# A change to a kernel

A Trainium2 kernel in raw Bass. Each change is traced through the code before it is run; then its result is given, and at the end why.

## The inputs

From the reference program:

~~~python
D_MODEL = 1024
BATCH = 1
SEQ = 256
DEPTH = 1
MEM_LEN = 256
HEAD_DIM = 128
ATTN_HEADS = 6
ATTN_KV_HEADS = 2
ATTN_GROUP = ATTN_HEADS // ATTN_KV_HEADS
WINDOW = 128
BLOCK = 128
ROPE_DIM = HEAD_DIM // 4
ROPE_THETA = 500000.0
LRU_WIDTH = 768
LRU_BLOCKS = 6
LRU_BLOCK_W = LRU_WIDTH // LRU_BLOCKS
CONV_WIDTH = 4
CONV_LEFT = CONV_WIDTH // 2
LRU_C = 8.0
MEM_HEADS = 4
N_BRANCH = 3
PEER_HEADS = 8
PEER_KEYS = 128
PEER_EXPERTS = PEER_KEYS * PEER_KEYS
PEER_QDIM = 256
PEER_HALF = PEER_QDIM // 2
PEER_TOPK = 16
PEER_CHUNK = 128
EPS = 1e-6
NEG_INF = -1e30
ATTN_Q_W = ATTN_HEADS * HEAD_DIM
ATTN_KV_W = ATTN_KV_HEADS * HEAD_DIM
MEM_Q_W = MEM_HEADS * HEAD_DIM
GATE_W = N_BRANCH * D_MODEL
IN_W = ATTN_Q_W + 2 * ATTN_KV_W + 2 * LRU_WIDTH + MEM_Q_W + GATE_W
DEPTH_2 = 2
N_MIXERS = 2
D_FF = 4 * D_MODEL
RMS_EPS = 1e-6
NEG_INF_2 = -1e30
GDN_HEADS = D_MODEL // 128
GDN_DK = 128
GDN_DV = 128
GDN_CONV = 5
GDN_CHUNK = 64
GDN_QKV = GDN_HEADS * (2 * GDN_DK + GDN_DV)
def setup_inputs(seed=0):
    out = dict(first_inputs(seed))
    for name, value in second_inputs(seed + 1).items():
        if name != "x":
            out[name + "_2"] = value
    return out
def setup_inputs(seed=0):
    import zlib
    import numpy as np
    out = dict(_drawn_inputs(seed))
    spreads = {}
    factors = {'g_mix': 2.789,
     'g_mem': 7.456,
     'gate_b': 6.191,
     'attn_sink': 64.0,
     'lru_br': 8.0,
     'lru_bi': 6.516,
     'norm_mix_2': 3.122,
     'norm_final_2': 23.495,
     'rel_bias_2': 50.368,
     'gdn_norm_w_2': 16.45,
     'g_ffn': 8.0,
     'norm_mlp_2': 8.0,
     'dswa_w_in_2': 2.858,
     'dswa_w_out_2': 2.842}
    for name, (base, spread) in spreads.items():
        noise = np.random.default_rng([zlib.crc32(name.encode()), seed]).standard_normal(out[name].shape)
        drawn = base * np.exp(spread * noise) if base else spread * noise
        out[name] = __import__('jax').numpy.asarray(drawn.astype(out[name].dtype))
    for name, factor in factors.items():
        out[name] = (out[name] * factor).astype(out[name].dtype)
    return out
~~~

## The kernel

This version passes the check below. Parts that the changes do not touch are left out, as marked.

~~~python
from contextlib import ExitStack
import numpy as np
import concourse.bass as bass
from concourse import mybir
F32 = mybir.dt.float32
I32 = mybir.dt.int32
U32 = mybir.dt.uint32
F32R = mybir.dt.float32r
ALU = mybir.AluOpType
ACT = mybir.ActivationFunctionType
AX = mybir.AxisListType
P = 128
S = 256
TT = S // P
D = 1024
KC = D // P
RING = 4
UNIT = 2048
# ... lines 19 to 27 left out
PEER_H, TOPK, KEYS = 8, 16, 128
GDN_H = 8
# ... lines 30 to 94 left out
    before = (i[:, None] <= i[None, :]).astype(np.float32)
# ... lines 96 to 113 left out
        self.sem, self.n, self.turn = sem, 0, 0
# ... lines 115 to 120 left out
        self.start, self.each, self.turn = self.n, each, i * each
    def leave(self, turns):
        assert self.n - self.start == self.each, (self.n - self.start, self.each)
        self.n, self.turn = self.start + turns * self.each, 0
# ... lines 125 to 139 left out
    def __init__(self, k, at=0):
        self.k, self.at = k, at
# ... lines 142 to 145 left out
def halves(ap):
    return ap.rearrange("p (a b) -> p a b", a=2)
# ... lines 148 to 161 left out
def stream(k, sp, until):
    until = min(until, UNITS)
    u = k.issued
    def load(slot, unit):
        sp.dma_start(k.ring[:, slot, :], k.weights[bass.ds(unit, 1), :, :].rearrange("a p n -> p (a n)"))\
          .then_inc(k.w_loaded[slot], 16)
# ... lines 168 to 186 left out
def loaded(k, pe, u, turn=0):
    pe.wait_ge(k.w_loaded[u % RING], 16 * (u // RING + 1) + turn * 16)
def slot(k, u):
    return k.ring[:, u % RING, :].rearrange("p (c n) -> p c n", c=8)
def unit_T(k, pe, u, srcT, out, turn=0):
    loaded(k, pe, u, turn)
    w = slot(k, u)
    for nb in range(2):
        for c in range(8):
            last = pe.matmul(out[:, nb * S:(nb + 1) * S], w[:, c, nb * P:(nb + 1) * P], srcT[:, c, :],
                             start=(c == 0), stop=(c == 7))
    last.then_inc(k.unit_done, 1)
def unit_N(k, pe, u, srcT, out, turn=0, first=True, final=True):
    loaded(k, pe, u, turn)
    w = slot(k, u)
    for tt in range(TT):
        for c in range(8):
            last = pe.matmul(out[tt], srcT[:, c, tt * P:(tt + 1) * P], w[:, c, :],
                             start=(first and c == 0), stop=(final and c == 7))
# ... lines 206 to 214 stand in the diff
    dve.wait_ge(k.hi_ready, turn + (u - k.whole_units + 1))
    dve.tensor_tensor(k.ring_lo[:, u % RING, :], k.ring[:, u % RING, :], plain(k.w_hi[:, u % 2, :]), ALU.subtract).then_inc(k.lo_ready, 1)
def unit_parts(k, u):
    return [ap.rearrange("p (c n) -> p c n", c=8) for ap in (k.w_hi[:, u % 2, :], k.ring_lo[:, u % RING, :])]
def split_ready(k, pe, u, n, turn=0):
# ... lines 220 to 225 left out
    for tt in range(TT):
# ... lines 227 to 233 left out
def unit_T_split(k, pe, u, h_hi, h_lo, out, turn=0):
    hi, lo = unit_parts(k, u)
    for nb in range(2):
# ... lines 237 to 243 left out
def unit_T_wide(k, pe, u, h_hi, h_both, banks, turn=0):
    hi, lo = unit_parts(k, u)
    split_ready(k, pe, u, 0, turn)
    for nb in range(2):
# ... lines 248 to 255 left out
class Seam:
# ... lines 257 to 259 left out
        self.at = 4 * n
        self.rest_at = 4 * (n - k.queries)
        self.steps = 2 * (n - k.doubles)
        at = 48 + 8 * (n % 2)
# ... lines 264 to 273 left out
    def round_hi(self, act, j):
        act.wait_ge(self.k.x_turned, self.at + j + 1)
        for c in range(2):
            n = 2 * j + c
            last = act.activation(self.k.hT_hi[:, n, :], self.k.ps[self.banks[j]][:, c * S:(c + 1) * S], ACT.Copy,
                                  scale=self.gcol[:, n:n + 1])
# ... lines 280 to 291 left out
        for tt in range(TT):
# ... lines 293 to 302 left out
    def unit(self, pe, u, out, early):
# ... lines 304 to 328 left out
        part(2, range(early, 4)).then_inc(k.unit_done, 1)
class QuerySeam(Seam):
# ... lines 331 to 337 left out
    def copy(self, act, j):
        act.wait_ge(self.k.x_turned, self.at + j + 1)
        for c in range(2):
            n = 2 * j + c
            last = act.activation(self.k.hT[:, n, :], self.k.ps[self.banks[j]][:, c * S:(c + 1) * S], ACT.Copy,
                                  scale=self.gcol[:, n:n + 1])
# ... lines 344 to 346 left out
        for tt in range(TT):
# ... lines 348 to 350 left out
class DoubleSeam(Seam):
    def __init__(self, k, gcol, banks):
# ... lines 353 to 355 left out
        self.x_sums, self.w_sums, self.mean, self.inner, self.both, self.product = (
            k.small[:, 4 * n:4 * n + 4] for n in range(6))
        self.roots, self.spare = k.small[:, 24:28], k.small[:, 28:29]
        self.one = carve(k, 8 * D, TT, P)
        (self.weighed, self.x_squared, self.w_squared, self.factor_ready, self.root_ready, self.one_ready) = (
            ctx_sem(k, "double_" + n) for n in ("weighed", "x_squared", "w_squared", "factor", "root", "one"))
    def squares(self, act, dh, tt):
        at, n = slice(dh * 512, (dh + 1) * 512), 2 * dh + tt
# ... lines 364 to 370 left out
    def factors(self, dve, own):
        raw, m, e, both = self.inner[:, 0:2], self.mean[:, 0:2], self.product[:, 0:2], self.both
# ... lines 373 to 387 left out
        dve.reciprocal(both[:, 2:4], e).then_inc(self.factor_ready, 1)
        dve.wait_ge(self.root_ready, 1)
        for tt in range(TT):
            last = dve.tensor_scalar(self.one[:, tt, :], self.k.ident, self.roots[:, 2 + tt:3 + tt], None, ALU.mult)
        last.then_inc(self.one_ready, 1)
    def take_root(self, act):
        act.wait_ge(self.factor_ready, 1)
        act.activation(self.roots, self.both, ACT.Sqrt).then_inc(self.root_ready, 1)
    def normed(self, dve):
        for tt in range(TT):
# ... lines 398 to 410 left out
class LastNorm:
# ... lines 412 to 416 left out
        self.added, self.at = k.x_added, 4 * k.seams
# ... lines 418 to 426 left out
        at = slice(half * 512, (half + 1) * 512)
# ... lines 428 to 445 left out
    def scale_right(self, act, tt):
        act.wait_ge(self.root_ready, self.steps_at + tt + 1)
        act.activation(self.k.x[:, tt, 512:D], self.w[:, tt, 512:D], ACT.Copy,
                       scale=self.root[:, tt:tt + 1]).then_inc(self.scaled, 1)
    def store(self, sp):
        for tt in range(TT):
# ... lines 452 to 455 left out
    for tt in range(TT):
# ... lines 457 to 466 left out
def ctx_sem(k, name):
    return k.stack.enter_context(k.nc.semaphore(name))
def col(k, name, n=1, at=0):
    return k.cols[:, COL[name] + at:COL[name] + at + n]
# ... lines 471 to 501 left out
def done_mark(k, pe, sem):
    pe.matmul(k.ps[7][0:1, 511:512], k.ident[:, 0:1], k.ident[:, 0:1], start=True, stop=True).then_inc(sem, 1)
# ... lines 504 to 517 left out
    m.free = lay.at
    start = 2 * FF // P * S
    at = -(-m.free // P) * P - start
# ... lines 521 to 527 left out
def projections(k):
    m, ps, U = k.mix, k.ps, FIRST
# ... lines 530 to 549 left out
    parts = [
# ... lines 551 to 560 left out
    with k.nc.Block() as block:
# ... lines 562 to 572 left out
        def _(pe):
# ... lines 574 to 605 left out
            for name, units, turned, src, _ in parts:
                for n in range(units):
                    bank = acc[use % 2]
# ... lines 609 to 625 left out
        def _(act):
# ... lines 627 to 638 left out
            def high(n):
# ... lines 640 to 642 left out
                for j in range(4):
                    act.wait_ge(k.turned, 4 * n + j + 1)
                    for i in range(2):
                        last = act.activation(dst[0][:, 2 * j + i, :], turn_ps[j][:, i * S:(i + 1) * S], ACT.Copy,
                                              scale=g[:, 2 * j + i:2 * j + i + 1])
# ... lines 648 to 654 left out
            for name, units, _, _, dst in parts:
                for n in range(units):
# ... lines 657 to 660 left out
                    act.activation(dst(n), halves(acc[use % 2][:, :]), func).then_inc(acc_out, 1)
# ... lines 662 to 669 left out
                    if use == 9:
                        act.wait_ge(lam_abs, 1)
                        act.activation(soft[1], soft[0], ACT.Exp, scale=-1.0).then_inc(lam_exp, 1)
                    use += 1
        @block.vector
        def _(dve):
            def rows(n):
                dve.wait_ge(k.squares, TT * (n + 1))
                own.up(dve.tensor_scalar(st[n][:, 2:4], st[n][:, 0:2], 1.0 / D, EPS, ALU.mult, ALU.add))
                own.settle(dve)
                dve.reciprocal(st[n][:, 4:6], st[n][:, 2:4]).then_inc(k.mean_ready, 1)
                dve.wait_ge(k.root_ready, n + 1)
                for tt in range(TT):
                    dve.tensor_scalar(scaled_rows[n][:, tt, :], opened[n][0][:, tt, :], st[n][:, 6 + tt:7 + tt], None,
                                      ALU.mult).then_inc(k.scaled, 1)
            def low(n):
# ... lines 686 to 696 left out
            def angles():
# ... lines 698 to 704 left out
                both = range(2)
# ... lines 706 to 779 left out
def attention(k):
    m, ps, U = k.mix, k.ps, FIRST
# ... lines 782 to 809 left out
    with k.nc.Block() as block:
# ... lines 811 to 884 left out
        def _(act):
# ... lines 886 to 895 left out
            def gate_tanh(n):
                act.wait_ge(k.unit_done, gate_place(n) + 1)
                for b in range(2):
                    act.activation(k.gatesT[:, 2 * n + b, :], acc[n % 2][:, b * S:(b + 1) * S], ACT.Tanh,
                                   scale=0.5, bias=k.half_b[:, 2 * n + b:2 * n + b + 1]).then_inc(gate_out, 1)
# ... lines 901 to 1069 left out
def flat(ap):
    return ap.rearrange("p h s -> p (h s)")
def merge(k, seam):
    ps, U = k.ps, FIRST
# ... lines 1074 to 1091 left out
    with k.nc.Block() as block:
# ... lines 1093 to 1096 left out
        def _(pe):
# ... lines 1098 to 1112 left out
            for nb in range(8):
# ... lines 1114 to 1118 left out
                parts = (("hi", branch_hi), ("lo", branch_hi), ("hi", lambda c: branch_lo[:, c, :]))
                def part_of(n, b):
                    lo, end = chunks[b]
                    bank = ps[2 * (nb % 2) + b // 2][:, (b % 2) * S:(b % 2 + 1) * S]
# ... lines 1123 to 1153 left out
            for n in range(1, 4):
                bank = out_bank[n]
# ... lines 1156 to 1222 left out
GROUPS = S // GROUP_T
# ... lines 1224 to 1233 left out
def peer(k, begin, seam):
    ps, U = k.ps, FIRST
    F, Q = U["peer"], U["peer_q"]
# ... lines 1237 to 1245 left out
    top = lay.take(TT, PEER_H, TOPK)
# ... lines 1247 to 1269 left out
    before = k.whole_units
# ... lines 1271 to 1274 left out
    bank = [ps[2 + g % 6] for g in range(GROUPS)]
# ... lines 1276 to 1393 left out
    def scalar(act):
# ... lines 1395 to 1399 left out
        for h in range(PEER_H + 1):
# ... lines 1401 to 1403 left out
            if h >= 1:
                act.wait_ge(score_mm, h)
                for tt in range(TT):
                    last = act.activation(sc[:, h - 1, tt].rearrange("p q k -> p (q k)"),
                                          ps[2 + (h - 1) % 2][:, tt * S:(tt + 1) * S], ACT.Copy,
                                          scale=begin.roots[:, tt:tt + 1])
# ... lines 1410 to 1429 left out
        for j in range(EARLY_R):
# ... lines 1431 to 1434 left out
            if j == 2:
                act.activation(flat(k.hT), flat(scaled), ACT.Copy).then_inc(scaled_here, 1)
# ... lines 1437 to 1439 left out
        act.activation(slotsT[:, 0:2, :], halves(ps[4][:, :]), ACT.Copy).then_inc(slots_ready, 1)
# ... lines 1441 to 1471 left out
    def vector(dve):
        low_done = [0]
        def low():
# ... lines 1475 to 1493 left out
        def factor():
# ... lines 1495 to 1506 left out
        dve.tensor_tensor(scaled, k.hT[:, :, :], over(begin.spread, KC), ALU.mult).then_inc(query_scaled, 1)
        for h in range(PEER_H):
            if h == 1:
                dve.wait_ge(k.rounded_out, k.rounds + 1)
                dve.wait_ge(k.x_saved, 16)
                dve.tensor_tensor(k.x_r[:, :], flat(scaled), plain(flat(k.hT_hi)), ALU.subtract).then_inc(h_split, 1)
# ... lines 1513 to 1530 left out
        first = top[:, :, :, 0:1].to_broadcast([P, TT, PEER_H, TOPK])
        dve.tensor_tensor(shifted, top, first, ALU.subtract).then_inc(shift_ready, 1)
# ... lines 1533 to 1539 left out
        parts = index_f.rearrange("p t (h q) a -> p t h q a", q=2)
# ... lines 1541 to 1631 left out
def gdn_layout(k):
    g = k.gdn = Kernel()
    lay = Layout(k, 0)
    H = GDN_H
    g.qkvT = lay.take(3 * H, S)
    g.zT = lay.take(H, S)
    g.A = lay.take(H, 4, P)
# ... lines 1639 to 1650 left out
    SYS = 4 * H
# ... lines 1652 to 1663 left out
    g.product = spare[:, 0:2 * P]
def gdn_project(k, seam):
    g, ps, U, H = k.gdn, k.ps, FIRST, GDN_H
# ... lines 1667 to 1684 left out
    (ab_here, ab_mm, gdn_raw, conv_ready, silu_done, square_ready, norm_mm, inv_ready, inv_root, spread_inv,
     inv_used, pick_ready, dt_abs, dt_exp, ab_act, ab_round, ab_split, cum_here, sums_mm, sums_ready, sums_exp,
     g_turned, rows_round, zeros_set, picks_made, rates_ready, inv_clear, inv_halves, first_z_out) = (ctx_sem(k, n) for n in names)
    g.scaled, g.evacuated, g.first_z_out, g.cleared = inv_used, gdn_raw, first_z_out, zeros_set
    SYS = 4 * H
# ... lines 1690 to 1696 left out
    def silu(act, n):
        act.wait_ge(conv_ready, n + 1)
        pair = flat(g.qkvT[:, 2 * n:2 * n + 2, :])
        act.activation(pair, pair, ACT.Silu).then_inc(silu_done, 1)
        if n < 8:
            act.wait_ge(silu_done, n + 1)
            if n >= 2:
                act.wait_ge(norm_mm, n - 1)
            act.activation(flat(square[:, n % 2]), pair, ACT.Square).then_inc(square_ready, 1)
# ... lines 1706 to 1715 left out
    g.silu, g.silu_done, g.conv_side, g.conv_sides = silu, silu_done, conv_side, sides
# ... lines 1717 to 1733 left out
    def tensor(pe):
# ... lines 1735 to 1773 left out
        for n in range(10):
# ... lines 1775 to 1781 left out
            if n == 7:
                pe.wait_ge(sums_ready, 1)
                pe.transpose(turned_G, g.G.rearrange("p s h -> p (s h)"), k.ident).then_inc(g_turned, 1)
# ... lines 1785 to 1792 left out
    def scalar(act):
# ... lines 1794 to 1804 left out
        for n in range(12):
# ... lines 1806 to 1809 left out
            for b in range(2):
                act.activation(g.qkvT[:, 2 * n + b, :], halves(ps[n % 2][:, :])[:, b, :], ACT.Copy,
                               scale=taps[:, middle + b:middle + b + 1])
# ... lines 1813 to 1827 left out
            if n == 3:
                act.wait_ge(ab_mm, 2)
                act.activation(th, b_of, ACT.Tanh, scale=0.5).then_inc(ab_act, 1)
            if n == 4:
                act.wait_ge(dt_abs, 1)
                act.activation(soft[1], soft[0], ACT.Exp, scale=-1.0).then_inc(dt_exp, 1)
            if n == 8:
# ... lines 1835 to 1838 left out
                for s in range(4):
                    last = act.activation(g.row_parts[0][0:SYS, s, :], turned_G, ACT.Copy,
                                          scale=g.rows_of[:, s:s + 1])
# ... lines 1842 to 1844 left out
        act.activation(g.zT[:, 0:2, :], halves(ps[0][:, :]), ACT.Copy).then_inc(first_z_out, 1)
    def vector(dve):
# ... lines 1847 to 1875 left out
        def scale(n):
# ... lines 1877 to 1937 left out
        for m in range(H):
            scale(m)
# ... lines 1940 to 1942 left out
def gdn_solve(k, seam):
    g, ps, U, H = k.gdn, k.ps, FIRST, GDN_H
    B, Q, SYS = 32, P // 2, 4 * GDN_H
    Z = U["gdn_z"]
    by_sys = lambda ap: ap.rearrange("p h s n -> p (h s) n")
    A, V, VT = by_sys(g.A), by_sys(g.V), by_sys(g.VT)
# ... lines 1949 to 1954 stand in the diff
    lay = Layout(k, g.at_A)
    v1, state = lay.take(2 * H, P), lay.take(2 * H, P)
    rhs, v2 = g.kq.rearrange("p h (d n) -> p (h d) n", d=2), carve(k, g.at_v, 2 * H, P)
    lay = Layout(k, g.at_kdec + 2 * H * S)
    o, junk = lay.take(2 * H, P), lay.take(4, P)
    gated, from_state = carve(k, g.at_kdec, H, S), carve(k, g.at_kdec, 2 * H, P)
    oT = [k.spare_r[:, n * H * S:(n + 1) * H * S].rearrange("p (h s) -> p h s", h=H) for n in range(2)]
    o_sum, o_eps, o_inv, o_root = (k.small[:, n * 16:(n + 1) * 16] for n in range(4))
    names = ("decay_mm", "decays_ready", "keys_mm", "system_built", "third_turned", "solved_set",
             "kq_mm", "kq_out", "intra_ready", "pool_done", "z_out", "natural_mm", "natural_out", "leaf_side",
             "e_mm", "e_out", "d_mm", "half_done", "placed_V", "placed_VT", "wide_mm", "wide_out", "last_mm",
             "level_done", "v1_mm", "v1_out", "state_mm", "state_out", "ks_mm", "rhs_ready", "v2_mm", "v2_out",
             "o_mm", "eps_set", "o_square", "o_roots", "o_scaled", "o_turned", "o_gated", "o_round", "o_split", "qs_mm", "qs_out")
    (decay_mm, decays_ready, keys_mm, system_built, third_turned, solved_set, kq_mm, kq_out, intra_ready,
     pool_done, z_out, natural_mm, natural_out, leaf_side, e_mm, e_out, d_mm, half_done, placed_V, placed_VT,
     wide_mm, wide_out, last_mm, level_done, v1_mm, v1_out, state_mm, state_out, ks_mm, rhs_ready, v2_mm, v2_out,
     o_mm, eps_set, o_square, o_roots, o_scaled, o_turned, o_gated, o_round, o_split,
     qs_mm, qs_out) = (ctx_sem(k, "g_" + n) for n in names)
    own = k.steps
    RI, RA, KK, NAT = (ps[1], ps[0]), ps[2:4], ps[4:6], ps[6:8]
# ... lines 1975 to 1981 stand in the diff
        return slice(b * B, (b + n) * B)
    def banked(bank, n, at=slice(None)):
        return bank[at, :].rearrange("p (s n) -> p s n", n=n)
    def group(ap, q):
        return ap[:, 4 * q:4 * q + 4, :].rearrange("p c n -> p (c n)")
    def gpsimd(pool):
        pool.wait_ge(k.unit_done, Z + 1)
        pool.tensor_tensor(k.hT[:, :, :], plain(k.hT_hi[:, :, :]), plain(k.hT_lo[:, :, :]), ALU.add).then_inc(pool_done, 1)
        pool.wait_ge(system_built, H)
        pool.memset(V[:, :, B:P], 0.0).then_inc(pool_done, 1)
    def tensor(pe):
        def keys(h):
            pe.wait_ge(g.scaled, min(6 + h, H))
            if h >= 2:
                pe.wait_ge(system_built, h - 1)
            for tt in range(TT):
# ... lines 1998 to 2007 stand in the diff
            for n, src in enumerate((g.kT, g.vT)):
                for tt in range(TT):
                    last = pe.transpose(NAT[h % 2][:, (2 * n + tt) * P:(2 * n + tt + 1) * P],
                                        src[:, h, tt * P:(tt + 1) * P], k.ident)
            last.then_inc(natural_mm, 1)
        k.whole_units += WHOLE_Z
        for h in range(H):
            if h == 0:
                pe.wait_ge(g.evacuated, H + H // 2)
            elif h == 1:
                pe.wait_ge(g.first_z_out, 1)
# ... lines 2019 to 2026 left out
            pe.matmul(RI[h % 2][:, :], g.ident_r, flat(g.far_i), start=False, stop=True).then_inc(decay_mm, 1)
            keys(h)
        pe.wait_ge(decays_ready, H)
        for h in range(H):
            for tt in range(TT):
                c = slice(tt * P, (tt + 1) * P)
                at = (h % 2) * S + tt * P
                last = pe.matmul(ps[h // 2][:, at:at + P], g.kT[:, h, c], g.qT[:, h, c], start=True, stop=True)
            if h % 2:
# ... lines 2036 to 2047 stand in the diff
                for to, of in blocks:
                    last = pe.matmul(bank[rows(to), c * B:(c + 1) * B], A[rows(of), sys, rows(to)],
# ... lines 2050 to 2056 stand in the diff
                    if to == 2 or c % 4 < 2:
                        pe.matmul(bank_t[rows(to), c * B:(c + 1) * B], sideV[rows(to), sys, :],
                                  side_E[batch][rows(to), c, :], start=True, stop=True)
            for c in range(16):
                sys = 16 * batch + c
                for to, of in blocks:
                    if to == 0 or c % 4 >= 2:
                        last = pe.matmul(bank[rows(of), c * B:(c + 1) * B], side_E[batch][rows(to), c, :],
                                         sideV[rows(to), sys, :], start=True, stop=True)
            last.then_inc(d_mm, 1)
        def level6_e(batch, bank):
            for c in range(8):
                sys, to = 8 * batch + c, slice(c % 2 * Q, c % 2 * Q + Q)
# ... lines 2070 to 2072 left out
        def level6_d(batch, bank):
            pe.wait_ge(wide_out, batch + 1)
            for c in (0, 2, 1, 3, 4, 6, 5, 7):
                sys = 8 * batch + c
                at = slice(c * Q, (c + 1) * Q)
                if c % 4 < 2:
                    last = pe.matmul(bank[0:Q, at], V[0:Q, sys, 0:Q], wide_E[batch % 2][0:Q, c, :],
                                     start=True, stop=True)
                else:
# ... lines 2082 to 2094 stand in the diff
        pe.wait_ge(half_done, 1)
        for batch in range(4):
            if batch == 2:
                pe.wait_ge(half_done, 2)
            level6_e(batch, ps[batch])
            if batch >= 1:
                level6_d(batch - 1, ps[4 + batch - 1])
        level6_d(3, ps[7])
        def products(q, bank, lhs, rhs_of, done):
# ... lines 2104 to 2127 left out
        def read_out(q):
# ... lines 2129 to 2132 left out
            for hh in range(2):
                h = 2 * q + hh
                for tt in range(TT):
                    f, s = tt, 1 - tt
                    at = slice((2 * hh + tt) * P, (2 * hh + tt + 1) * P)
                    pe.matmul(ps[4 + q][:, at], g.intraT[:, h, first_s[f], :], v1[:, 2 * h + f, :],
                              start=False, stop=False)
                    last = pe.matmul(ps[4 + q][:, at], g.intraT[:, h, second_s[s], :], v2[:, 2 * h + s, :],
                                     start=False, stop=(hh == 1 and tt == TT - 1))
            last.then_inc(o_mm, 1)
# ... lines 2143 to 2174 stand in the diff
                if tt == 0:
                    seam.turn(pe, n - 1)
            last.then_inc(k.unit_done, 1)
    def scalar(act):
        for h in range(H):
            act.wait_ge(decay_mm, h + 1)
            if h >= 2:
                act.wait_ge(system_built, h - 1)
            for s in range(2):
                act.activation(g.dA[:, h % 2, s, :], RA[h % 2][:, s * P:(s + 1) * P], ACT.Exp, scale=-1.0,
                               bias=g.G[:, s, h:h + 1])
            for s in range(4):
                last = act.activation(g.intraT[:, h, s, :], RI[h % 2][:, s * P:(s + 1) * P], ACT.Exp,
# ... lines 2188 to 2194 stand in the diff
            act.activation(flat(kq[:, 2 * n:2 * n + 2, :]), ps[n][:, :], ACT.Copy).then_inc(kq_out, 1)
        def natural(h):
            act.wait_ge(natural_mm, h + 1)
            nat = NAT[h % 2]
            for tt in range(TT):
                act.activation(g.kdec[:, h, tt, :], nat[:, tt * P:(tt + 1) * P], ACT.Copy,
                               scale=g.kd[:, 3 * tt, h:h + 1])
            for t in range(2):
                act.activation(g.bv[:, h, t, :], nat[:, (2 + t) * P:(3 + t) * P], ACT.Copy,
# ... lines 2204 to 2226 stand in the diff
        def wide_copy(batch):
            act.wait_ge(wide_mm, batch + 1)
            if batch >= 2:
                act.wait_ge(last_mm, batch - 1)
            for c in range(2):
                last = act.activation(wide_E[batch % 2][0:Q, c::2, :],
# ... lines 2233 to 2239 stand in the diff
        e_copy(1, ps[1])
# ... lines 2241 to 2254 stand in the diff
                by_way = ps[bank + q][:, :].rearrange("p (h d n) -> p h d n", h=2, d=2)
                act.activation(dst[:, 4 * q:4 * q + 4:2, :], by_way[:, :, 0, :], ACT.Copy)
                for hh in range(2):
                    h = 2 * q + hh
                    last = act.activation(dst[:, 2 * h + 1, :], by_way[:, hh, 1, :], ACT.Copy,
                                          scale=g.beta[:, s, h:h + 1])
                last.then_inc(out, 1)
        solution(v1_mm, v1_out, v1, 0, first_s[1])
# ... lines 2263 to 2268 stand in the diff
            act.wait_ge(qs_mm, q + 1)
            for c in range(4):
                h, tt = 2 * q + c // 2, c % 2
                last = act.activation(from_state[:, 4 * q + c, :], ps[4 + q][:, c * P:(c + 1) * P], ACT.Copy,
                                      scale=g.eG[:, 2 - tt, h:h + 1])
            last.then_inc(qs_out, 1)
        solution(v2_mm, v2_out, v2, 0, second_s[1])
        def round_out(q):
            act.wait_ge(o_gated, q + 1)
            heads = slice(2 * q, 2 * q + 2)
            act.activation(oT[0][:, heads, :], gated[:, heads, :], ACT.Copy).then_inc(o_round, 1)
        for q in range(GROUPS):
            act.wait_ge(o_mm, q + 1)
            for c in range(4):
                act.activation(junk[:, c, :], ps[4 + q][:, c * P:(c + 1) * P], ACT.Square,
                               accum_out=o_sum[:, 4 * q + c:4 * q + c + 1]).then_inc(o_square, 1)
# ... lines 2285 to 2290 stand in the diff
        for n in range(2, 4):
            split_hi(k, act, U["gdn_out"] + n)
        seam.round_hi(act, 0)
        split_hi(k, act, U["mlp1_0"])
        seam.round_hi(act, 1)
        seam.round_hi(act, 2)
    def vector(dve):
# ... lines 2298 to 2300 left out
        for h in range(H):
# ... lines 2302 to 2308 left out
            last.then_inc(system_built, 1)
# ... lines 2310 to 2313 left out
        dve.wait_ge(system_built, H)
        own.settle(dve)
        for b in (3, 0, 1, 2):
            turned = dve.transpose(leaf[rows(b)], A[rows(b), :, rows(b)].rearrange("p s j -> p j s"))
            if b == 3:
                turned.then_inc(third_turned, 1)
            else:
# ... lines 2321 to 2346 stand in the diff
            dve.tensor_copy(V[rows(1), systems, rows(0)], banked(bank, B, rows(1)))
            dve.tensor_copy(by_head(VT[rows(0), systems, rows(1)])[:, :, 0:2, :],
                            by_head(banked(bank_t, B, rows(0)))[:, :, 0:2, :])
            dve.tensor_copy(by_head(V[rows(3), systems, rows(2)])[:, :, 2:4, :],
                            by_head(banked(bank, B, rows(3)))[:, :, 2:4, :]).then_inc(half_done, 1)
# ... lines 2352 to 2355 left out
        for batch in range(4):
            dve.wait_ge(last_mm, batch + 1)
            d = ps[4 + batch][:, :].rearrange("p (h s n) -> p h s n", h=2, s=4)
            heads = slice(2 * batch, 2 * batch + 2)
            dve.tensor_copy(g.VT[0:Q, heads, 0:2, Q:P], d[0:Q, :, 0:2, :])
            dve.tensor_copy(g.V[Q:P, heads, 2:4, 0:Q], d[Q:P, :, 2:4, :]).then_inc(level_done, 1)
        for h in range(H):
            dve.wait_ge(kq_out, h // 2 + 1)
            at = g.intraT[:, h].rearrange("p (d t) n -> p d (t n)", d=2)
            dve.tensor_tensor(at, at, kq[:, h:h + 1, :].to_broadcast([P, 2, S]), ALU.mult).then_inc(intra_ready, 1)
# ... lines 2366 to 2374 left out
                if c < 3:
                    own.up(last)
            last.then_inc(rhs_ready, 1)
# ... lines 2378 to 2385 stand in the diff
            heads = slice(2 * q, 2 * q + 2)
            dve.tensor_tensor(oT[1][:, heads, :], gated[:, heads, :], plain(oT[0][:, heads, :]), ALU.subtract)\
               .then_inc(o_split, 1)
        for q in range(GROUPS):
            at = slice(4 * q, 4 * q + 4)
# ... lines 2391 to 2421 left out
def mlp(k, layer, seam, following=None, ending=None):
    ps, F1, F2 = k.ps, FIRST[f"mlp1_{layer}"], FIRST[f"mlp2_{layer}"]
# ... lines 2424 to 2429 left out
    B = N1 * layer
# ... lines 2431 to 2438 left out
    def wide_split_hi(act, u):
# ... lines 2440 to 2442 left out
        act.activation(wide_hi[:, u % RING], slot(k, u), ACT.Copy).then_inc(k.hi_ready, 1)
# ... lines 2444 to 2452 left out
    def tensor(pe):
        def up(i, first):
            for n in range(RING):
                if not first:
                    pe.wait_ge(sum_square, i * (2 * RING) + (2 * (B + n - RING) + 1))
# ... lines 2458 to 2464 left out
        pe.wait_ge(sum_square, 2 * (B + N1 - 2) + 1)
        lo_units = k.ring_lo.rearrange("p r (c n) -> p c r n", c=8)
        hi_units = wide_hi.rearrange("p r c n -> p c r n")
        for pair in range(2):
            for q in range(4):
                u = F2 + 8 * pair + 2 * q
                at = slice(0, RING, 3) if u % RING == RING - 1 else slice(u % RING, u % RING + 2)
                parts = ((mid_hi, hi_units), (mid_lo, hi_units), (mid_hi, lo_units))
                def product(n, tt):
# ... lines 2474 to 2479 left out
                if q < 3:
                    for n in range(3):
                        split_ready(k, pe, u + 1, n)
                        if pair == 0 and n == 0:
                            pe.wait_ge(mid_ready, B + 4 * (q + 1))
                        for tt in range(TT):
                            last = product(n, tt)
                else:
                    if pair == 0:
                        pe.wait_ge(mid_ready, B + 4 * (q + 1))
# ... lines 2490 to 2500 left out
    def scalar(act):
        def turn(i, first, last=False):
            for n in range(RING):
# ... lines 2504 to 2510 left out
                if not (first and n < 2):
                    act.wait_ge(mid_ready, i * RING + (B + n - 1))
                if first and n == 0:
                    act.activation(flat(mid[:, 0]), ps[0][:, :], ACT.Copy).then_inc(lows_out, 1)
# ... lines 2515 to 2518 left out
                act.wait_ge(sum_square, i * (2 * RING) + 2 * (B + n + 1))
# ... lines 2520 to 2543 left out
    def vector(dve):
# ... lines 2545 to 2548 left out
        def turn(i, first=False, last=False):
            for n in range(RING):
                if last and n == 3:
                    wide_split_lo(dve, F2 + 1)
                dve.wait_ge(lows_out, i * RING + (B + n + 1))
# ... lines 2554 to 2556 left out
                else:
# ... lines 2558 to 2560 left out
                    dve.wait_ge(sum_square, i * (2 * RING) + 2 * (B + n) + 1)
# ... lines 2562 to 2568 left out
                dve.wait_ge(mid_round, i * RING + (B + n + 1))
                at = bass.ds(i * (2 * RING) + 2 * n, 2)
                dve.tensor_tensor(mid_lo[:, at, :], m, plain(mid_hi[:, at, :]), ALU.subtract).then_inc(mid_ready, 1)
        turn(0, first=True)
# ... lines 2573 to 2602 left out
    for tt in range(TT):
        src = bass.AP(k.bias_dram.tensor, j * DELTAS + tt * P, [[1, P], [DS_PER * DELTAS, G], [1, S]])
        pool.dma_start(k.ds.bias[:, j % 2, :, tt * S:(tt + 1) * S], src).then_inc(here, 16)
def ds_layer(k, seam, following):
    ps, F, O = k.ps, FIRST["ds_in"], FIRST["ds_out"]
# ... lines 2608 to 2640 left out
    def tensor(pe):
        def unit(n):
            bank = ps[n % 2]
# ... lines 2644 to 2662 left out
        def turn(j, groups=range(G)):
# ... lines 2664 to 2732 left out
        def first_out(m):
            split_ready(k, pe, O, m)
            pe.wait_ge((o_round, o_split, o_round)[m], 8)
# ... lines 2736 to 2746 left out
        pe.wait_ge(o_round, 2 * J)
# ... lines 2748 to 2773 left out
    def scalar(act):
        def evacuate(n):
            act.wait_ge(k.unit_done, F + n + 1)
            v = V_UNITS[n - 9]
            for tt in range(TT):
                last = act.activation(d.v[:, tt, v * S:(v + 1) * S], ps[n % 2][:, tt * S:(tt + 1) * S], ACT.Copy,
                                      scale=seam.root[:, tt:tt + 1])
# ... lines 2781 to 2797 left out
        def round_out(j):
            rows, c = out_rows(j), j // 2
            act.wait_ge(pv, j + 1)
            act.activation(d.oT[0][rows, c:c + 4:3, :], halves(ps[6][rows, :]), ACT.Copy).then_inc(o_round, 1)
            act.activation(d.oT[0][rows, c + 6, :], ps[7][rows, 0:S], ACT.Copy).then_inc(o_round, 1)
# ... lines 2803 to 2848 left out
    def vector(dve):
# ... lines 2850 to 2876 left out
        def split_out(j):
            rows, c = out_rows(j), j // 2
            for n, (at, src) in enumerate(((slice(c, c + 4, 3), halves(ps[6][rows, :])),
                                           (slice(c + 6, c + 7), ps[7][rows, 0:S].rearrange("p (a s) -> p a s", a=1)))):
                dve.wait_ge(o_round, 2 * j + n + 1)
# ... lines 2882 to 2900 left out
        for tt in range(TT):
# ... lines 2902 to 3007 left out
def build(nc, args, out):
# ... lines 3009 to 3014 left out
    with ExitStack() as stack:
        k.stack = stack
        def sb(name, shape, dt=F32):
            return stack.enter_context(nc.sbuf_tensor("s_" + name, shape, dt))
        with ExitStack() as first:
            def low(name, *dims):
                return first.enter_context(nc.sbuf_tensor("s_" + name, [P, *dims], F32R))
# ... lines 3022 to 3029 left out
        k.hT = sb("hT", [P, KC, S])
# ... lines 3031 to 3035 left out
        k.rows = sb("rows", [P, NROWS])
# ... lines 3037 to 3040 left out
        k.slots = sb("slots", [P, 3, S])
        k.ps = [stack.enter_context(nc.psum_tensor(f"bank{n}", [P, 512], F32)) for n in range(8)]
        k.ident = k.consts[:, CON["ident"]:CON["ident"] + P]
# ... lines 3044 to 3047 left out
        k.unit_done = ctx_sem(k, "unit_done")
# ... lines 3049 to 3062 left out
def program(k):
    mixer_layout(k)
    high = Layout(k, k.ARENA - 2 * UNIT - TT * D - 2 * S)
# ... lines 3066 to 3079 left out
def lay_out(i):
    w_in = i["w_in"][0]
    at = np.cumsum([0, HEADS * P, KV_HEADS * P, KV_HEADS * P, 768, 768, MEM_HEADS * P, 3 * D])
# ... lines 3083 to 3115 left out
    parts = {
# ... lines 3117 to 3124 left out
    rows = np.concatenate([i["attn_sink"][0], i["gdn_a_log_2"][0].ravel(), i["gdn_dt_bias_2"][0].ravel()])
# ... lines 3126 to 3146 left out
~~~

## The check

Each version is built for the chip and then run in the instruction-level simulator with its race detector on. The run must end, and the outputs must be finite and agree with the reference within bounds. A version can fail by a data race, a semaphore race, a deadlock, NaN or inf, wrong values, a read of memory that it has not written, or a refusal by the build. The simulator fills memory that was never written with NaN and refuses most reads of bytes that still belong to an earlier tile. The race detector takes semaphore waits and drains, with what follows from them, as order. Queue order serves between TensorE's matmuls and transposes, except in the row-tile case below; on another engine it does not order a compute instruction's write after an earlier compute instruction's read, whatever the distance. It also counts as data races, when nothing orders them, two engines on one PSUM bank and 32-partition quadrant, reads included; two matmuls from different row tiles of one tiling mode into one bank and quadrant; and two Pool instructions in which different Q7 cores both read or both write the same 16 partitions, the cores being counted from each operand's start partition. A wait on an engine's compute instruction covers its earlier compute instructions. Most reads of SBUF or PSUM bytes last written under another tensor's name are refused, padding included.

## Change 1, to the kernel above

~~~diff
--- before.py
+++ after.py
@@ -206,9 +206,11 @@
     last.then_inc(k.unit_done, 1)
 def plain(ap):
     return ap.bitcast(F32)
-def split_hi(k, act, u, turn=0, ring_turn=0):
+def split_hi(k, act, u, turn=0, ring_turn=0, free=None):
     act.wait_ge(k.w_loaded[u % RING], 16 * (u // RING + 1) + ring_turn * 16)
-    if u >= 2:
+    if free is not None:
+        act.wait_ge(k.unit_done, free)
+    elif u >= 2:
         act.wait_ge(k.unit_done, turn + (u - 1))
     act.activation(k.w_hi[:, u % 2, :], k.ring[:, u % RING, :], ACT.Copy).then_inc(k.hi_ready, 1)
 def split_lo(k, dve, u, turn=0):
@@ -1949,6 +1951,11 @@
     SIDES = len(g.conv_sides)
     sideV, sideVT = V[:, :, 0:B], VT[:, :, 3 * B:4 * B]
     leaf, one, solved = V[:, :, 0:B], g.one, A[:, :, 3 * B:4 * B]
+    HB = B // 2
+    leaf_E = third_low = flat(k.slots[:, 1:3, :]).rearrange("p (s n) -> p s n", n=HB)
+    turn_bank = (ps[1], ps[2], ps[3], ps[1])
+    def both(ap):
+        return bass.AP(ap.tensor, ap.offset, [list(ap.ap[0]), [HB * (P + 1), 2], *(list(d) for d in ap.ap[1:])])
     kq = g.kq
     side_E = [carve(k, g.at_v + n * 16 * B, 16, B) for n in range(2)]
     wide_E = [carve(k, g.at_v + 32 * B + n * 8 * Q, 8, Q) for n in range(2)]
@@ -1975,7 +1982,6 @@
     blocks = [(0, 1), (2, 3)]
     GROUPS = H // 2
     first_s, second_s = (0, 3), (1, 2)
-    z_heads = (None, (0, 1, 2), (3, 4, 5), (6, 7))
     members = [[(2 * q + hh, d) for hh in range(2) for d in range(2)] for q in range(GROUPS)]
     system = (lambda h, s: g.VT[:, h, s, :] if s < 2 else g.V[:, h, s, :])
     def rows(b, n=1):
@@ -1998,10 +2004,14 @@
                 c = slice(tt * P, (tt + 1) * P)
                 last = pe.matmul(KK[h % 2][:, c], g.kT[:, h, c], g.kT[:, h, c], start=True, stop=True)
             last.then_inc(keys_mm, 1)
-        def z_unit(n):
-            if n == 3:
-                pe.wait_ge(z_out, 1)
-            unit_T(k, pe, Z + n, k.hT, ps[4 + n % 2])
+        def z_half(n, nb, out):
+            loaded(k, pe, Z + n)
+            w = slot(k, Z + n)
+            for c in range(8):
+                last = pe.matmul(out[:, nb * S:(nb + 1) * S], w[:, c, nb * P:(nb + 1) * P], k.hT[:, c, :],
+                                 start=(c == 0), stop=(c == 7))
+            if nb == 1:
+                last.then_inc(k.unit_done, 1)
         def natural(h):
             if h >= 2:
                 pe.wait_ge(natural_out, h - 1)
@@ -2036,12 +2046,39 @@
                 last.then_inc(kq_mm, 1)
         pe.wait_ge(system_built, H)
         pe.wait_ge(pool_done, 1)
-        for n in range(1, 4):
-            z_unit(n)
-            for h in z_heads[n]:
-                if h == 4:
-                    pe.wait_ge(g.silu_done, 12)
-                natural(h)
+        for nb in range(2):
+            z_half(1, nb, ps[5])
+        natural(0)
+        natural(1)
+        z_half(2, 0, ps[4])
+        natural(2)
+        natural(3)
+        z_half(2, 1, ps[4])
+        pe.wait_ge(g.silu_done, 12)
+        natural(4)
+        natural(5)
+        def leaf_e(bank):
+            pe.wait_ge(kq_out, 4)
+            pe.wait_ge(leaf_side, 1)
+            for sys in range(SYS):
+                for b in range(4):
+                    low = A[rows(b), sys, b * B:b * B + HB] if b < 3 else third_low[rows(3), sys, :]
+                    last = pe.matmul(bank[b * B:b * B + HB, sys * HB:(sys + 1) * HB], low, sideVT[rows(b), sys, HB:B],
+                                     start=True, stop=True)
+            last.then_inc(e_mm, 1)
+        def leaf_d(bank):
+            pe.wait_ge(e_out, 1)
+            pe.wait_ge(leaf_side, 2)
+            for sys in range(SYS):
+                for b in range(4):
+                    top = slice(b * B, b * B + HB)
+                    last = pe.matmul(bank[rows(b), sys * HB:(sys + 1) * HB], sideV[top, sys, :], leaf_E[top, sys, :],
+                                     start=True, stop=True)
+            last.then_inc(d_mm, 1)
+        leaf_e(ps[2])
+        natural(6)
+        natural(7)
+        leaf_d(ps[3])
         def level5_e(batch, bank):
             for c in range(16):
                 sys = 16 * batch + c
@@ -2050,7 +2087,7 @@
                                      sideVT[rows(of), sys, :], start=True, stop=True)
             last.then_inc(e_mm, 1)
         def level5_d(batch, bank_t, bank):
-            pe.wait_ge(e_out, batch + 1)
+            pe.wait_ge(e_out, batch + 2)
             for c in range(16):
                 sys = 16 * batch + c
                 for to, of in blocks:
@@ -2082,13 +2119,12 @@
                     last = pe.matmul(bank[Q:P, at], wide_E[batch % 2][0:Q, c, :], V[0:Q, sys, 0:Q],
                                      start=True, stop=True)
             last.then_inc(last_mm, 1)
-        pe.wait_ge(kq_out, 4)
-        pe.wait_ge(leaf_side, 1)
+        pe.wait_ge(leaf_side, 4)
         level5_e(0, ps[0])
         level5_e(1, ps[1])
-        pe.wait_ge(z_out, 3)
+        pe.wait_ge(z_out, 2)
         pe.wait_ge(natural_out, H)
-        pe.wait_ge(leaf_side, 2)
+        pe.wait_ge(leaf_side, 5)
         level5_d(0, ps[4], ps[5])
         level5_d(1, ps[6], ps[7])
         pe.wait_ge(placed_VT, 1)
@@ -2143,32 +2179,42 @@
         def turn(q):
             pe.wait_ge(o_scaled, q + 1)
             for c in range(4):
-                last = pe.transpose(ps[q][:, c * P:(c + 1) * P], o[:, 4 * q + c, :], k.ident)
+                last = pe.transpose(turn_bank[q][:, c * P:(c + 1) * P], o[:, 4 * q + c, :], k.ident)
             last.then_inc(o_turned, 1)
         out_bank = lambda n, tt: ps[(4 + 2 * n + tt) % 8][:, 0:S]
-        def out_of(n, tt, parts, heads):
+        def out_of(n, tt, parts, heads, first=(0, 0), final=(2, H - 1)):
             hi, lo = unit_parts(k, U["gdn_out"] + n)
             for m in parts:
                 split_ready(k, pe, U["gdn_out"] + n, m)
                 for h in heads:
                     last = pe.matmul(out_bank(n, tt), oT[m == 1][:, h, tt * P:(tt + 1) * P], (hi, hi, lo)[m][:, h, :],
-                                     start=(m == 0 and h == 0), stop=(m == 2 and h == H - 1))
+                                     start=((m, h) == first), stop=((m, h) == final))
             return last
         for q in range(GROUPS):
             read_out(q)
             if q >= 1:
                 turn(q - 1)
+            if q < 2:
+                z_half(3, q, ps[0])
+        early = lambda tt, parts, heads: out_of(0, tt, parts, heads, final=(1, H - 1))
         pe.wait_ge(o_round, 2)
         for tt in range(TT):
-            out_of(0, tt, (0,), range(4))
+            early(tt, (0,), range(4))
+        pe.wait_ge(o_gated, 1)
         turn(3)
+        pe.wait_ge(o_round, 3)
+        for tt in range(TT):
+            early(tt, (0,), range(4, 6))
+        for tt in range(TT):
+            early(tt, (2,), range(6))
         pe.wait_ge(o_round, 4)
         for tt in range(TT):
-            out_of(0, tt, (0,), range(4, H))
+            early(tt, (0, 2), range(6, H))
         pe.wait_ge(o_split, 4)
         for tt in range(TT):
-            last = out_of(0, tt, (1, 2), range(H))
+            last = early(tt, (1,), range(H))
         last.then_inc(k.unit_done, 1)
+        pe.wait_ge(z_out, 3)
         for n in range(1, 4):
             for tt in range(TT):
                 last = out_of(n, tt, (0, 1, 2), range(H))
@@ -2188,7 +2234,10 @@
                                       bias=g.negG[:, s, h:h + 1])
             last.then_inc(decays_ready, 1)
         k.whole_units += WHOLE_Z
+        act.wait_ge(system_built, H)
+        act.activation(third_low[rows(3)], A[rows(3), :, 3 * B:3 * B + HB], ACT.Copy).then_inc(solved_set, 1)
         act.wait_ge(third_turned, 1)
+        act.wait_ge(solved_set, 1)
         act.activation(solved, one, ACT.Copy).then_inc(solved_set, 1)
         for n in range(4):
             act.wait_ge(kq_mm, n + 1)
@@ -2204,23 +2253,30 @@
                                scale=g.beta[:, t, h:h + 1])
             act.activation(g.bv[:, h, 2:4, :], halves(nat[:, 2 * P:4 * P]), ACT.Copy).then_inc(natural_out, 1)
         act.activation(o_root[:, 0:1], k.ident[:, 0:1], ACT.Silu)
-        for n in range(1, 4):
+        def gate_out(n, bank):
             act.wait_ge(k.unit_done, Z + n + 1)
-            act.activation(g.zT[:, 2 * n:2 * n + 2, :], halves(ps[4 + n % 2][:, :]), ACT.Silu).then_inc(z_out, 1)
-            for h in z_heads[n]:
-                natural(h)
-            if n == 2:
-                split_hi(k, act, Z + 4)
-            if n == 1:
-                g.silu(act, 10)
-                g.silu(act, 11)
-                act.wait_ge(g.first_z_out, 1)
-                act.activation(g.zT[:, 0:2, :], g.zT[:, 0:2, :], ACT.Silu)
+            act.activation(g.zT[:, 2 * n:2 * n + 2, :], halves(bank[:, :]), ACT.Silu).then_inc(z_out, 1)
+        gate_out(1, ps[5])
+        natural(0)
+        natural(1)
+        g.silu(act, 10)
+        g.silu(act, 11)
+        natural(2)
+        natural(3)
+        act.wait_ge(g.first_z_out, 1)
+        act.activation(g.zT[:, 0:2, :], g.zT[:, 0:2, :], ACT.Silu)
+        gate_out(2, ps[4])
+        natural(4)
+        natural(5)
+        act.wait_ge(e_mm, 1)
+        act.activation(leaf_E, ps[2][:, :].rearrange("p (s n) -> p s n", n=HB), ACT.Copy, scale=-1.0).then_inc(e_out, 1)
+        natural(6)
+        natural(7)
         def place(dst, side, b, first=0, n=4):
             view = lambda ap: ap.rearrange("p (h s) n -> p h s n", s=4)[:, :, first:first + n, :]
             return act.activation(view(dst[rows(b), :, rows(b)]), view(side[rows(b)]), ACT.Copy)
         def e_copy(batch, bank):
-            act.wait_ge(e_mm, batch + 1)
+            act.wait_ge(e_mm, batch + 2)
             for to, _ in blocks:
                 last = act.activation(side_E[batch][rows(to)], banked(bank, B, rows(to)), ACT.Copy, scale=-1.0)
             last.then_inc(e_out, 1)
@@ -2233,7 +2289,7 @@
                                       ps[batch][c * Q:(c + 1) * Q, 0:4 * Q].rearrange("p (s n) -> p s n", n=Q),
                                       ACT.Copy, scale=-1.0)
             last.then_inc(wide_out, 1)
-        act.wait_ge(leaf_side, 1)
+        act.wait_ge(leaf_side, 4)
         act.wait_ge(g.cleared, 2)
         e_copy(0, ps[0])
         place(VT, sideVT, 2).then_inc(placed_VT, 1)
@@ -2241,14 +2297,14 @@
         place(VT, sideVT, 0, 0, 2)
         place(VT, sideVT, 1, 0, 2).then_inc(placed_VT, 1)
         wide_copy(0)
-        act.wait_ge(leaf_side, 2)
+        act.wait_ge(leaf_side, 5)
         act.wait_ge(pool_done, 2)
         place(V, sideV, 2, 2, 2)
         wide_copy(1)
         place(V, sideV, 3, 2, 2).then_inc(placed_V, 1)
         wide_copy(2)
         wide_copy(3)
-        split_hi(k, act, Z + 5)
+        split_hi(k, act, Z + 4, free=Z + 1)
         def solution(mm, out, dst, bank, s):
             for q in range(GROUPS):
                 act.wait_ge(mm, q + 1)
@@ -2263,6 +2319,7 @@
         for q in range(GROUPS):
             act.wait_ge(state_mm, q + 1)
             act.activation(group(state, q), ps[4 + q][:, :], ACT.Copy).then_inc(state_out, 1)
+        split_hi(k, act, Z + 5, free=Z + 1)
         act.wait_ge(eps_set, 1)
         act.activation(o_root[:, 0:1], k.ident[:, 0:1], ACT.Sqrt)
         for q in range(GROUPS):
@@ -2285,6 +2342,8 @@
             act.wait_ge(o_square, 4 * (q + 1))
             act.activation(o_root[:, 4 * q:4 * q + 4], o_sum[:, 4 * q:4 * q + 4], ACT.Sqrt, scale=1.0 / P,
                            bias=o_eps[:, 0:1]).then_inc(o_roots, 1)
+            if q == 3:
+                gate_out(3, ps[0])
             if q >= 1:
                 round_out(q - 1)
         round_out(3)
@@ -2321,26 +2380,35 @@
                 own.up(turned)
         dve.wait_ge(third_turned, 1)
         own.settle(dve)
-        dve.wait_ge(solved_set, 1)
-        for j in range(B - 1):
-            n = B - 1 - j
-            out = g.product[:, 0:n * (j + 1)].rearrange("p (a b) -> p a b", a=n)
-            factor = leaf[:, j, j + 1:B].rearrange("p (a b) -> p a b", b=1).to_broadcast([P, n, j + 1])
-            row = solved[:, j, 0:j + 1].rearrange("p (a b) -> p a b", a=1).to_broadcast([P, n, j + 1])
-            below = solved[:, j + 1:B, 0:j + 1]
+        dve.wait_ge(solved_set, 2)
+        for j in range(HB - 1):
+            n = HB - 1 - j
+            out = g.product[:, 0:2 * n * (j + 1)].rearrange("p (h a b) -> p h a b", h=2, a=n)
+            factor = both(leaf[:, j, j + 1:HB].rearrange("p (a b) -> p a b", b=1).to_broadcast([P, n, j + 1]))
+            row = both(solved[:, j, 0:j + 1].rearrange("p (a b) -> p a b", a=1).to_broadcast([P, n, j + 1]))
+            below = both(solved[:, j + 1:HB, 0:j + 1])
             own.up(dve.tensor_tensor(out, factor, row, ALU.mult))
             own.settle(dve)
             own.up(dve.tensor_tensor(below, below, out, ALU.subtract))
             own.settle(dve)
-        dve.transpose(sideVT.rearrange("p s i -> p i s"), solved).then_inc(leaf_side, 1)
+        def side_rows(at):
+            return dve.transpose(sideVT[:, :, at].rearrange("p s i -> p i s"), solved[:, at, :])
+        low, high = slice(0, HB), slice(HB, B)
+        side_rows(high).then_inc(leaf_side, 1)
         dve.transpose(sideV.rearrange("p s c -> p c s"), solved.rearrange("p i c -> p c i")).then_inc(leaf_side, 1)
-        dve.wait_ge(leaf_side, 2)
+        side_rows(low).then_inc(leaf_side, 1)
+        dve.wait_ge(d_mm, 1)
+        dve.tensor_tensor(sideVT[:, :, high], sideVT[:, :, high], ps[3][:, :].rearrange("p (s n) -> p s n", n=HB),
+                          ALU.add).then_inc(leaf_side, 1)
+        dve.wait_ge(leaf_side, 4)
+        dve.transpose(sideV, sideVT).then_inc(leaf_side, 1)
+        dve.wait_ge(leaf_side, 5)
         dve.wait_ge(pool_done, 2)
         own.up(dve.tensor_copy(V[rows(1), :, rows(1)], sideV[rows(1)]))
         dve.wait_ge(placed_VT, 1)
         own.settle(dve)
         def update(batch, bank_t, bank):
-            dve.wait_ge(d_mm, batch + 1)
+            dve.wait_ge(d_mm, batch + 2)
             systems = slice(16 * batch, 16 * batch + 16)
             by_head = lambda ap: ap.rearrange("p (h s) n -> p h s n", s=4)
             dve.tensor_copy(VT[rows(2), systems, rows(3)], banked(bank_t, B, rows(2)))
@@ -2378,8 +2446,10 @@
         split_lo(k, dve, U["gdn_out"] + 1)
         def gate(q):
             dve.wait_ge(o_turned, q + 1)
+            if q == 3:
+                dve.wait_ge(z_out, 3)
             heads = slice(2 * q, 2 * q + 2)
-            dve.scalar_tensor_tensor(out=flat(gated[:, heads, :]), in0=ps[q][:, :], scalar=col(k, "gdn_norm"),
+            dve.scalar_tensor_tensor(out=flat(gated[:, heads, :]), in0=turn_bank[q][:, :], scalar=col(k, "gdn_norm"),
                                      in1=flat(g.zT[:, heads, :]), op0=ALU.mult, op1=ALU.mult).then_inc(o_gated, 1)
         def split_out(q):
             dve.wait_ge(o_round, q + 1)
~~~

### Trace

1. Hunks in order.
 - `split_hi` gains `free`, replacing its `unit_done` wait.
 - New names: `HB`=16, `leaf_E`/`third_low` in `k.slots[:, 1:3, :]`, `turn_bank`, and `both`, an AP with an extra [16·129, 2] dim. `z_heads` goes.
 - PE: `z_unit` becomes `z_half`. Z1 goes to ps[5], Z2 to ps[4], and Z3 moves to read-out in ps[0]. `leaf_e` uses ps[2] and `leaf_d` ps[3]. `e_mm`, `e_out` and `d_mm` counts shift by one, and the `leaf_side` waits become 4 and 5.
 - PE tail: turns use ps[1], [2], [3], [1]. `out_of` takes `first`/`final`, and `early` runs part 2 before part 1.
 - ACT: `third_low` copy, `gate_out`, `leaf_E` copy, later `split_hi` of Z+4 and Z+5, Z3's gate at q==3.
 - DVE: two 16-row solves at once, partial transposes, an add from ps[3], a re-transpose, and a `z_out` wait in `gate(3)`.

2. `both`. `leaf` and `solved` are [P, 32, 32] views with row step 128. Moving 16 rows and 16 columns is 16·128+16 = 2064 = `HB * (P + 1)`. At j=0, `leaf[:, 0, 1:16]` pairs with row 16, columns 17..31. At j=14, n=1 and the second copy writes row 31, columns 16..30. Every access stays inside columns 0..31 of the view. Free dims are [2][n][j+1], three, which the Trainium skill gives as the two-tensor form's 3-D patterns. `g.product` needs 2·n·(j+1): 2·8·8 = 128 at j=7, under 256.

3. Is the algebra right? `leaf[s, j, i]` is A[i, s, j], so `solved` holds X[i, c], `sideVT[c, s, i]` = X[i, c], and `sideV[i, s, c]` = X[i, c]. Before correction X is block diagonal, its off block being the zeros of `one`. `leaf_e` forms out[j, i'] = Σ A[c, j]·X[i', c] with j low and i' high; the low c contribute zero. The copy scales by -1. `leaf_d` forms Σ X[j, c]·E[j, i'], which is -(X2·L21·X1) transposed, and DVE adds it to `sideVT[:, :, high]`. That is the missing block in the orientation `sideVT` uses. `dve.transpose(sideV, sideVT)` then swaps c and i per system, giving X again.

4. Block 3 of A lies in `solved`, columns 96..127. ACT copies columns 96..111 of `rows(3)` to `third_low` after `act.wait_ge(system_built, H)`. Could `solved` be written while ACT still reads it? `act.wait_ge(solved_set, 1)` orders ACT's write after its own read, and `third_turned` covers DVE's read. DVE now waits `solved_set` 2. PE sees `third_low` through `leaf_side` 1, which DVE reaches after `solved_set` 2. `leaf_E` overwrites the same bytes only after `e_mm` 1, when `leaf_e` has read them.

5. Matmul shapes. `leaf_e` has K=32 at partition 32b, M=16, 16 columns, output at 32b; 32 systems × 16 fill 512 columns. `leaf_d` has K=16 at 32b and M=32. Row tile b always meets quadrant b, so no bank quadrant gets two row tiles. Starts are 0/32/64/96, as the Trainium skill's TensorE page requires. Does the `leaf_E` copy read unwritten PSUM? Partitions 16..31 of each quadrant were skipped by `leaf_e`, but the kq products for h=4 and 5 filled ps[2] on all partitions. Those values are finite, and `leaf_d` reads only `top`.

6. Leaf bank and side ordering. `leaf_e` waits `kq_out` 4, freeing banks 0..3. `leaf_d` waits `leaf_side` 2 (`sideV`) and `e_out` 1. While PE reads the high columns of `sideVT`, `side_rows(low)` writes the low ones: disjoint. DVE's add follows `d_mm` 1, after both PE readers and, through PE's `leaf_side` 2 wait, after its own high transpose. The last transpose waits `leaf_side` 4, covering the low rows; its overwrite of `sideV` follows `leaf_d`. Consumers moved from 1/2 to 4/5, matching `sideVT` then `sideV`.

7. Counts: `e_mm` leaf 1, level5 2 and 3; `e_copy` waits batch+2. `e_out` is 1, 2, 3 and `level5_d` waits batch+2. `d_mm` likewise, and `update` waits batch+2. All agree.

8. ACT against PE up to level 5. PE: Z1, naturals 0, 1, half Z2, naturals 2, 3, half Z2, `silu_done` 12, naturals 4, 5, `leaf_e`, 6, 7, `leaf_d`. ACT: gate 1, naturals 0, 1, silu 10, 11, naturals 2, 3, gate 2, naturals 4, 5, `leaf_E`, 6, 7. Naturals 2 and 3 need v heads 2 and 3, silu 9, earlier. `natural(h)` waits `natural_out` h-1, which ACT reaches. DVE stops at `d_mm` 1, which needs `e_out` 1, and ACT needs nothing from DVE past `leaf_side` 1. The conv code is left out but must precede the printed contiguous run from the leaf loop to `update`. No cycle appears.

9. Removed waits. `z_out` 1 before Z3 guarded ps[5], which Z3 no longer uses. `z_out` 2 before `level5_d` covers ps[4] and ps[5].

10. Z3 in ps[0]. The second solution last used ps[0]. `read_out(0)` consumes `v2` heads 0 and 1 first; its wait is in left-out lines, though reading `v2` needs that same `v2_out`. Halves go at q=0 and q=1; the second start clears bits, not finished data. `gate_out(3)` waits `unit_done` Z+4, already issued by PE. `gate(3)` waits `z_out` 3 for `zT` heads 6 and 7; out bank n=2 is ps[0], guarded by `pe.wait_ge(z_out, 3)`. `k.hT` has no printed writer in between.

11. Does late Z3 stall the weight ring? Z+4, Z+5, Z+6 reuse the slots of Z, Z+1, Z+2; only Z+7 needs Z3, and it serves output unit 3. `split_hi` with `free=Z+1` needs only that the last split unit, Z itself, is finished, because units Z+1 to Z+3 do not use `w_hi`. `split_lo` of gdn_out+1 gets its `hi_ready` after the state copies, which do not depend on it: DVE issues that split after the `rhs_ready` loop.

12. Turns. `turn(0)` on ps[1] follows `read_out(1)`; `turn(3)` reuses ps[1] after `o_gated` 1, the read by `gate(0)`. `gate` reads `turn_bank[q]`. Output unit 2 in ps[1] follows `o_split` 4, hence `gate(3)`.

13. `early`: start at (0, 0), stop at (1, 7), and the calls cover 8 heads for each of 3 parts. Heads 4, 5 follow `o_round` 3, 6, 7 `o_round` 4, part 1 `o_split` 4. Part 2 needs the low split, issued on DVE before the gates. The wait for `o_round` 3 needs `gate(2)`, fed by `turn(2)`, already issued.

14. Weighing. No fault is found. The riskiest access is the shared `third_low`/`leaf_E` buffer, closed by `act.wait_ge(e_mm, 1)`; whether `k.slots` 1 and 2 are free here rests on left-out layout lines. The forecast is a pass.

Verdict before the run: it passes the check (chance of passing: 80 in 100).

### Result

The version passed the check. It also gave the right result on a Trainium2 chip.

## Why change 1 passed

A near version failed with a data race:

~~~text
RaceCondition: Single-core race (core 0)
WRITE(s_arena) without proper synchronization with prior op READ(s_arena) which is Activation instruction #712, but this WRITE is only synchronized with Activation instructions through #711.
Prior Instruction I-13547 : ACT Activation wait:S[g_third_turned]>=1 out=[dt.float32@s_slots_set+73984:[[768, 32], [1, 512]]] in=[dt.float32@s_arena_set+3547232:[[36864, 32], [128, 32], [1, 16]], 0, 1, 0] func=ActivationFunctionType.Copy  update:S[g_solved_set]++1
[cut]
~~~

From that version to this one:

~~~diff
--- before.py
+++ after.py
@@ -2235,6 +2235,8 @@
             last.then_inc(decays_ready, 1)
         k.whole_units += WHOLE_Z
+        act.wait_ge(system_built, H)
+        act.activation(third_low[rows(3)], A[rows(3), :, 3 * B:3 * B + HB], ACT.Copy).then_inc(solved_set, 1)
         act.wait_ge(third_turned, 1)
-        act.activation(third_low[rows(3)], A[rows(3), :, 3 * B:3 * B + HB], ACT.Copy).then_inc(solved_set, 1)
+        act.wait_ge(solved_set, 1)
         act.activation(solved, one, ACT.Copy).then_inc(solved_set, 1)
         for n in range(4):
~~~

The easiest place to break was ACT's own pair on `A`. `third_low` copies columns 96 to 111 of `rows(3)`, and the next ACT copy fills `solved`, which is `A[:, :, 3 * B:4 * B]` and covers those bytes.

The line that keeps it right is `act.wait_ge(solved_set, 1)`: the read increments `solved_set`, and the write waits for it. `third_turned` covers only DVE's read of that block, and DVE's `solved_set` wait of 2 takes in both ACT copies.

The near version placed the `third_low` copy directly after the `third_turned` wait, with no wait between it and the write to `solved`. Its message names I-13547, the Copy from `s_arena` into `s_slots` that waits on `g_third_turned`, as the prior READ, Activation #712. The unordered WRITE is synchronized with Activation only through #711. The writer is cut off; it is likely the `solved` copy, the next ACT instruction.

The rule comes from the check and the message: on an engine other than TensorE, queue order does not order a compute instruction's write after an earlier compute instruction's read. The skill pages call ScalarE's queue strict FIFO but state no rule for this pair. The near version on a chip: not run. Moving the read ahead needs `act.wait_ge(system_built, H)`, since `third_turned` no longer precedes it.

The trace in hindsight. Step 4 decided it: it asked whether `solved` could be written while ACT still reads it, and closed that with `act.wait_ge(solved_set, 1)`, the line the near version lacked. Recounted: 2064 for the second block, 128 of 256 elements in `g.product`, the shifted `e_mm`, `e_out` and `d_mm` counts, and output unit 2 in ps[0] and ps[1]. 

Step 14 named `leaf_E` over `third_low` as riskiest, while the near fault was the read of `A` feeding `third_low`. Steps 8, 10, 11 and 14 leaned on left-out lines: the conv code, `read_out`'s wait, the DVE loop and the layout of `k.slots`. The pass settles those doubts for the simulator run, and the chip run gave the right result.

To carry over. When a change makes an ACT copy save bytes that the next ACT instruction overwrites, check that a wait or an explicit drain orders the write after the read; a wait on another engine's read of those bytes does not by itself cover it.
